# Transformer stack with varied attention, squared-ReLU MLPs and product-key experts

A Trainium2 kernel in raw Bass, and a series of changes to it. Each change is traced through the code, then its result is given.

The kernel walks a fixed `SCHEDULE` of steps on four compute engines, and each step ends in a `Phases` barrier of four increments of `phase_end`. Weight panels stream into a two-slot `ring`; TensorE multiplies them with the transposed activations in `xT` into PSUM banks, and ScalarE and VectorE evacuate those banks under counting semaphores. Attention works on pairs of heads in two alternating buffer sets, with several semaphores primed by `AHEAD` so that the first passes need no special case. In an expert step GpSimd gathers rows into `urow` and `vrow`, eight slots at a time; VectorE forms the dot products and the diagonal weights in `diag`, ScalarE applies GELU, and TensorE accumulates the weighted rows. `u_used` and `v_used` count slots consumed and so release each row buffer for its next gather.

## The inputs

The reference program's inputs, by name, type and shape:

~~~text
x: float32 [1, 256, 1024]
w_in_a: float32 [1, 1024, 3072]
lam_a: float32 [1, 4, 64]
subln_a: float32 [1, 128]
w_out_a: float32 [1, 1024, 1024]
w_kv_shared: float32 [1024, 2048]
w_q_b: float32 [1, 1024, 1024]
w_out_b: float32 [1, 1024, 1024]
rel_bias: float32 [32, 16]
ln1_g: float32 [2, 1024]
ln1_b: float32 [2, 1024]
ln2_g: float32 [2, 1024]
ln2_b: float32 [2, 1024]
w_up: float32 [2, 1024, 4096]
w_down: float32 [2, 4096, 1024]
l0_attn_norm_2: float32 [1024]
l0_w_in_2: float32 [1024, 2608]
l0_cmp_pe_k_2: float32 [4, 32, 64]
l0_cmp_w1_k_2: float32 [4, 32, 64, 128]
l0_cmp_w2_k_2: float32 [4, 128, 64]
l0_cmp_pe_v_2: float32 [4, 32, 64]
l0_cmp_w1_v_2: float32 [4, 32, 64, 128]
l0_cmp_w2_v_2: float32 [4, 128, 64]
l0_w_out_2: float32 [1024, 1024]
l0_ffn_norm_2: float32 [1024]
l0_peer_wq_2: float32 [1024, 2048]
l0_peer_keys_2: float32 [8, 2, 128, 128]
l0_peer_u_2: float32 [16384, 1024]
l0_peer_v_2: float32 [16384, 1024]
l1_attn_norm_2: float32 [1024]
l1_w_in_2: float32 [1024, 3088]
l1_f_bias_2: float32 [16]
l1_w_out_2: float32 [1024, 1024]
l1_ffn_norm_2: float32 [1024]
l1_peer_wq_2: float32 [1024, 2048]
l1_peer_keys_2: float32 [8, 2, 128, 128]
l1_peer_u_2: float32 [16384, 1024]
l1_peer_v_2: float32 [16384, 1024]
final_norm_2: float32 [1024]
~~~

## The kernel

This version passes the check below. Parts that the changes do not touch are left out, as marked.

~~~python
from contextlib import ExitStack
import math
import numpy as np
import concourse.bass as bass
from concourse import mybir
F32 = mybir.dt.float32
U32 = mybir.dt.uint32
ALU = mybir.AluOpType
ACT = mybir.ActivationFunctionType
AX = mybir.AxisListType
P = 128
SEQ = 256
TILES = SEQ // P
D = 1024
KT = D // P
D_FF = 4 * D
NC = 512
PANEL = KT * NC
HD = 64
HEADS = 16
PAIRS = HEADS // 2
ALPHA = (2 * 2) ** 0.25
LN_EPS = 1e-5
RMS_EPS = 1e-6
LAM_INIT = 0.8 - 0.6 * math.exp(0.0)
NEG = -1.0e30
LOWEST = -3.0e38
SCALE = HD ** -0.5
BUCKETS, MAX_DIST = 32, 128
GROUPS, PER_GROUP = 4, 4
CMP_BLOCK, CMP_STRIDE = 32, 16
N_CMP = (SEQ - CMP_BLOCK) // CMP_STRIDE + 1
CW = 16
CMP_KT = CMP_BLOCK * HD // P
P_HEADS, N_KEYS, TOPK = 8, 128, 16
SLOTS = P_HEADS * TOPK
RING = 8
S_COLS = P + SEQ
MLP_CH = D_FF // NC
PCOLS = 3 * D
LINE = 384
SEQUENCE = (["in0"] * 6 + ["out0"] * 2 + ["mlp0"] * 16 + ["in1"] * 6 + ["out1"] * 2 + ["mlp1"] * 16
            + ["nsa"] * 5 + ["cmp"] * 4 + ["nsa_out"] * 2 + ["wq0"] * 4
            + ["fox"] * 6 + ["fox_out"] * 2 + ["wq1"] * 4)
N_PANELS = len(SEQUENCE)
FIRST = {name: SEQUENCE.index(name) for name in SEQUENCE}
CONSTS = {"ident": P, "causal": S_COLS, "upto": TILES * SEQ, "rcos": TILES * HD, "rsin": TILES * HD,
          "cbias": TILES * CW, "cmask": TILES * CW, "bdmask": 8, "iota": TOPK}
C_AT = {}
# ... lines 50 to 53 left out
C_COLS = _at
SMALL = {"wgate": KT * 48, "w2k": GROUPS * 2 * HD, "w2v": GROUPS * HD, "pe": 2 * GROUPS * CMP_KT,
         "wf": KT * HEADS}
S_AT = {}
# ... lines 58 to 61 left out
S_COLS_SMALL = _at
Z_WORDS = 17408
def shape_constants():
    c = np.zeros((P, C_COLS), np.float32)
    def put(name, a):
        at, w = C_AT[name]
        a = np.asarray(a, np.float32).reshape(a.shape[0], -1)
        c[:a.shape[0], at:at + w] = a
# ... lines 70 to 98 left out
KIND = ["diff", "block", "selected", "window", "forget"]
VALUES = [2 * D, 2 * D, D + 3 * GROUPS * HD, D + 5 * GROUPS * HD, 2 * D]
GAIN_ROWS = [(0, 2), (2, 2), (4, 2), (6, 2), (8, 1), (9, 1), (10, 1), (11, 1), (12, 1)]
WIDTH = {"in0": 6, "out0": 2, "in1": 6, "out1": 2, "nsa": 5, "nsa_out": 2, "wq0": 4, "fox": 6, "fox_out": 2,
         "wq1": 4}
def schedule():
    def layer_norm(source):
        return [("ln_sums", source), ("roots", TILES), ("ln_apply", None)]
    def rms_norm(source):
        return [("rms_sums", source), ("roots", TILES), ("rms_apply", None)]
    def experts(layer):
        steps = rms_norm("proj") + [("turn", "xn"), ("dense", f"wq{layer}"), ("keys", layer), ("choose", None),
                                    ("gate_exp", None), ("gate_norm", None)]
        for t in range(TILES):
            steps += [("experts", TILES * layer + t), ("fold", TILES * layer + t)]
        return steps
# ... lines 115 to 130 left out
SCHEDULE = schedule()
def over(base, dims):
    return bass.AP(base.tensor, base.offset, [list(base.ap[0])] + [list(d) for d in dims])
def build(nc, x, panels, gains, consts, line_consts, rel_bias, lam, subln, small, fbias, keys, u0, v0, u1, v1, out,
          probe=None):
    lines_dram = nc.dram_tensor("bias_lines", (HEADS, P, LINE), F32).ap()
    with ExitStack() as ctx:
        def sb(name, shape, dt=F32):
            return ctx.enter_context(nc.sbuf_tensor(name, shape, dt))
        def sem(name):
            return ctx.enter_context(nc.semaphore(name))
# ... lines 142 to 168 left out
        Z = sb("Z", [P, Z_WORDS])
        ps = ctx.enter_context(nc.psum_tensor("ps", [P, 8, NC], F32))
        def const(name, parts=P):
            at, w = C_AT[name]
            return cst[0:parts, at:at + w]
        def sw(name):
            at, w = S_AT[name]
            return smallw[:, at:at + w]
# ... lines 177 to 180 left out
            def __init__(self, at=0):
                self.at = at
            def __call__(self, *dims, dt=None, parts=P):
                n = int(np.prod(dims))
                a = Z[0:parts, self.at:self.at + n]
                self.at += n
                assert self.at <= Z_WORDS
                if dt is not None:
                    a = a.bitcast(dt)
                if len(dims) > 1:
                    names = "abcde"[:len(dims)]
                    a = a.rearrange(f"p ({' '.join(names)}) -> p {' '.join(names)}",
                                    **{k: v for k, v in zip(names[1:], dims[1:])})
                return a
# ... lines 195 to 200 left out
        S = [z(2, S_COLS) for _ in range(2)]
        PT = [z(2, S_COLS) for _ in range(2)]
# ... lines 203 to 299 left out
        PRIMED = [qk_done, s_done, s_read, pt_done, o_done, o_read, pt_ready, qk_ready,
                  c_tdone, c_hid, c_blk, c_act, k_tdone, k_tready, k_sdone, k_sready, k_read, line_done, line_read]
        AHEAD = 2
        class Phases:
            def __init__(self, eng):
                self.eng, self.n = eng, 0
            def __call__(self):
                self.n += 1
                self.eng.drain().then_inc(phase_end, 1)
                self.eng.wait_ge(phase_end, 4 * self.n)
        def apart(eng, *waits):
            for s, value in waits:
                eng.wait_ge(s, value)
            eng.sem_inc(waits_passed, 1)
# ... lines 314 to 329 left out
        def _(pe):
            phase = Phases(pe)
            mm, tr = nc.tensor.matmul, nc.tensor.transpose
            def panel(first, i2, u):
                n = first + u
                pe.wait_ge(landed[n % 2], 16 * (n // 2 + 1) + i2 * 8)
                return ring[:, n % 2, :]
            def transposed(src):
                for kt in range(KT):
                    for t in range(TILES):
                        at = (kt % 2) * SEQ + t * P
                        last = tr(ps[:, 4 + kt // 2, at:at + P], src[:, t, kt * P:(kt + 1) * P], ident)
                    if kt % 2:
                        last.then_inc(xt_done, 1)
            def project(first, count, done):
                def one(i2, u):
                    w = panel(first, i2, u)
                    pe.wait_ge(proj_read, i2 * 2 + (2 * (done + u) + 2))
                    for t in range(TILES):
                        for k in range(KT):
                            last = mm(ps[:, 2 * u + t, :], xT[:, k, t * P:(t + 1) * P],
                                      w[:, k * NC:(k + 1) * NC], start=k == 0, stop=k == KT - 1)
                        if t == 0:
                            last.then_inc(proj_ready, 1)
                    last.then_inc(panel_used, 1)
# ... lines 355 to 363 left out
            def narrow(w, cols):
                for t in range(TILES):
                    for k in range(KT):
                        mm(ps[:, 4 + t, 0:cols], xT[:, k, t * P:(t + 1) * P],
                           w[:, k * cols:(k + 1) * cols], start=k == 0, stop=k == KT - 1)
            def attend(call):
                base = PAIRS * call
                vcol, kind = VALUES[call], KIND[call]
                def front(i, u):
# ... lines 373 to 379 left out
                    last.then_inc(qk_done, 1)
                    apart(pe, (qk_ready, p + (AHEAD + 1)), (s_read, p + AHEAD))
                    for m in range(2):
                        q = qkT[u][m * HD:(m + 1) * HD, 0, :]
                        k = qkT[u][m * HD:(m + 1) * HD, 1, :]
                        forget = kind == "forget"
                        last = mm(ps[:, 2 + m, 0:P], q[:, 0:P], k[:, 0:P], start=True, stop=not forget)
                        if forget:
                            mm(ps[:, 2 + m, 0:P], fstage[u][:, m, 0, :], const("upto")[:, 0:P],
                               start=False, stop=True)
                        last = mm(ps[:, 2 + m, P:S_COLS], q[:, P:SEQ], k, start=True, stop=not forget)
                        if forget:
                            mm(ps[:, 2 + m, P:S_COLS], fstage[u][:, m, 0, :], const("upto")[:, 0:SEQ],
# ... lines 393 to 401 left out
                def back(i, u):
# ... lines 403 to 408 left out
                    last.then_inc(pt_done, 1)
                    apart(pe, (pt_ready, p + (AHEAD + 1)), (o_read, p + (AHEAD - 1)))
                    wide = kind == "diff"
                    w = P if wide else HD
# ... lines 413 to 421 left out
                        last = mm(ps[:, 6 + u, at[1]:at[1] + w], PT[u][:, m, 2 * P:3 * P], v[1],
                                  start=False, stop=True)
                    last.then_inc(o_done, 1)
                front(0, 0)
                with pe.Fori(0, PAIRS // 2 - 1) as i:
                    front(i, 1)
                    back(i, 0)
                    front(i + 1, 0)
                    back(i, 1)
                n = PAIRS // 2 - 1
                front(n, 1)
                back(n, 0)
                back(n, 1)
            def mlp(layer):
                base, first = MLP_CH * layer, FIRST[f"mlp{layer}"]
                def up(j, rel, i=0):
                    slot = (first + rel) % 2
                    pe.wait_ge(landed[slot], i * 32 + 16 * ((first + rel) // 2 + 1))
                    pe.wait_ge(up_read, j + base)
                    for t in range(TILES):
                        for k in range(KT):
                            last = mm(ps[:, 4 + t, :], xT[:, k, t * P:(t + 1) * P],
                                      ring[:, slot, k * NC:(k + 1) * NC], start=k == 0, stop=k == KT - 1)
                        if t == 0:
                            last.then_inc(up_done, 1)
                    last.then_inc(panel_used, 1)
                def down(j, par, rel, i=0, start=False, stop=False):
                    slot = (first + rel) % 2
                    pe.wait_ge(hidt_ready, j + base)
                    pe.wait_ge(hid_ready, j + (base + 1))
                    for k in range(4):
                        for t in range(TILES):
                            at = (k % 2) * SEQ + t * P
                            last = tr(ps[:, 6 + k // 2, at:at + P], hb[par][:, t, k * P:(k + 1) * P], ident)
                    last.then_inc(hidt_done, 1)
                    pe.wait_ge(landed[slot], i * 32 + 16 * ((first + rel) // 2 + 1))
                    pe.wait_ge(hidt_ready, j + (base + 1))
                    for k in range(4):
                        for t in range(TILES):
                            for n in range(2):
                                at = k * D + n * NC
                                last = mm(ps[:, 2 * t + n, :], hT[par][:, k, t * P:(t + 1) * P],
                                          ring[:, slot, at:at + NC], start=start and k == 0, stop=stop and k == 3)
                    last.then_inc(panel_used, 1)
                up(0, 0)
                up(1, 1)
                down(0, 0, 2, start=True)
# ... lines 469 to 474 left out
            def bias_lines():
                with pe.Fori(0, HEADS // 2) as i:
                    for u in range(2):
                        n = i * 2 + u
                        pe.wait_ge(line_read, n + (AHEAD - 1))
                        pe.wait_ge(wide_ready, n + 1)
                        mm(ps[:, u, 0:LINE], rb_wide[u], onehot, start=True, stop=True).then_inc(line_done, 1)
            def compress():
                first = FIRST["cmp"]
                with pe.Fori(0, 2) as i:
                    for g in range(GROUPS):
# ... lines 486 to 491 left out
                        last.then_inc(c_tdone, 1)
                        w = panel(first, i * 2, g // 2)
                        pe.wait_ge(c_act, e + (AHEAD - 1))
                        pe.wait_ge(c_blk, e + (AHEAD + 1))
# ... lines 496 to 502 left out
            def place():
                for g in range(GROUPS):
                    mm(ps[:, 0, g * CW:(g + 1) * CW], sw("w2k")[:, g * P:(g + 1) * P], hidT[:, g, :],
                       start=True, stop=True)
                for g in range(GROUPS):
                    mm(ps[:, 1, g * HD:(g + 1) * HD], hv[:, g, :], sw("w2v")[:, g * HD:(g + 1) * HD],
                       start=True, stop=True)
            def key_scores(call):
                base = P_HEADS * call
                with pe.Fori(0, P_HEADS // 2) as i:
                    for u in range(2):
# ... lines 514 to 527 left out
                        last.then_inc(k_sdone, 1)
            def expert_out(tile):
                for c in range(2):
                    mm(ps[:, c, :], zero[:, :], xT[:, 0:2, :], start=True, stop=False)
                with pe.Fori(0, SLOTS // RING) as j:
                    for s in range(RING):
                        pe.wait_ge(v_landed[s], j * 16 + 16 * (tile * (SLOTS // RING) + 1))
                        pe.wait_ge(diag_ready, j * RING + (tile * SLOTS + s + 1))
                        for c in range(2):
                            last = mm(ps[:, c, :], diag[s], vrow[s][:, c * NC:(c + 1) * NC],
                                      start=False, stop=False)
                        last.then_inc(v_used, 1)
                for c in range(2):
                    mm(ps[:, c, :], zero[:, :], xT[:, 0:2, :], start=False, stop=True)
# ... lines 542 to 577 left out
        def _(act):
            phase = Phases(act)
            copy, f = nc.scalar.copy, nc.scalar.activation
            def load_gain(norm):
                row, rows = GAIN_ROWS[norm]
                src = bass.AP(gains.tensor, row * D, [[0, P], [1, rows * D]])
                act.dma_start(gain[:, norm % 2, 0:rows * D], src).then_inc(gain_landed, 16)
            def evict_turned(call):
                for b in range(KT // 2):
                    act.wait_ge(xt_done, 4 * call + b + 1)
                    copy(xT[:, 2 * b:2 * b + 2, :], ps[:, 4 + b, :].rearrange("p (a b) -> p a b", a=2))
            def evict_proj(first, count, done):
                def one(i, u):
                    for t in range(TILES):
                        if t == 0:
                            apart(act, (proj_ready, i * 2 + (done + u + 1)))
                        else:
                            apart(act, (panel_used, i * 2 + (first + u + 1)))
                        copy(pj[:, t, bass.ds(i * (2 * NC) + u * NC, NC)],
                             ps[:, 2 * u + t, :]).then_inc(proj_read, 1)
                if count >= 4:
                    with act.Fori(0, count // 2) as i:
# ... lines 600 to 608 left out
                def evict_qk(i, u):
                    p = i * 2 + (base + u)
                    act.wait_ge(s_done, p + (AHEAD - 1))
                    act.wait_ge(qk_done, p + (AHEAD + 1))
                    copy(qkT[u], ps[:, u, :].rearrange("p (a b) -> p a b", a=2)).then_inc(qk_ready, 1)
                def exps(i, u):
                    p = i * 2 + (base + u)
                    act.wait_ge(o_read, p + (AHEAD - 1))
                    act.wait_ge(max_ready, p + 1)
                    for m in range(2):
                        for t in range(TILES):
                            a = S[u][:, m, 0:P] if t == 0 else S[u][:, m, P:S_COLS]
                            c = 2 * t + m
                            last = f(a, a, ACT.Exp, bias=nmax[u][:, c:c + 1], accum_out=sums[u][:, c:c + 1])
                    last.then_inc(p_ready, 1)
                def evict_pt(i, u):
                    p = i * 2 + (base + u)
                    act.wait_ge(o_done, p + (AHEAD - 1))
                    act.wait_ge(pt_done, p + (AHEAD + 1))
                    copy(PT[u], ps[:, 4:6, 0:S_COLS]).then_inc(pt_ready, 1)
# ... lines 629 to 639 left out
            def mlp(layer):
                base, first = MLP_CH * layer, FIRST[f"mlp{layer}"]
                def hidden(j, par, rel, i=0):
                    if not isinstance(j, int) or j + base >= 2:
                        act.wait_ge(hidt_done, j + (base - 1))
                    act.wait_ge(up_done, j + (base + 1))
                    f(hb[par][:, 0, :], ps[:, 4, :], ACT.Relu)
                    act.wait_ge(panel_used, i * 4 + (first + rel + 1))
                    f(hb[par][:, 1, :], ps[:, 5, :], ACT.Relu).then_inc(up_read, 1)
                    act.drain()
                    f(hb[par], hb[par], ACT.Square).then_inc(hid_ready, 1)
# ... lines 651 to 655 left out
            def key_scores(call):
                base = P_HEADS * call
                with act.Fori(0, P_HEADS // 2) as i:
                    for u in range(2):
                        n = i * 2 + (base + u)
                        act.wait_ge(k_sdone, n + (AHEAD - 1))
                        act.wait_ge(k_tdone, n + (AHEAD + 1))
                        copy(qT[u], ps[:, u, :].rearrange("p (a b c) -> p a b c", a=2, b=TILES)).then_inc(k_tready, 1)
                        act.wait_ge(k_read, n + (AHEAD - 1))
                        act.wait_ge(k_sdone, n + (AHEAD + 1))
                        copy(ks[u], ps[:, 2 + u, :].rearrange("p (a b) -> p a b", a=2 * TILES)).then_inc(k_sready, 1)
            turns, norms, done = 0, 0, 0
            for step, arg in SCHEDULE:
# ... lines 669 to 688 left out
                elif step == "dense":
                    if arg in ("wq0", "wq1"):
                        act.dma_start(keysT.rearrange("p a b -> p (a b)"), keys[int(arg[2])]).then_inc(keys_landed, 16)
                    evict_proj(FIRST[arg], WIDTH[arg], done)
                    done += WIDTH[arg]
                    if arg in ("wq0", "wq1"):
                        act.wait_ge(keys_landed, 16 * (int(arg[2]) + 1))
                elif step == "attend":
                    attend(arg)
                elif step == "mlp":
                    mlp(arg)
                elif step == "roots":
                    f(stat[:, 0:arg], stat[:, 16:16 + arg], ACT.Sqrt)
                    if arg == TILES:
                        norms += 1
# ... lines 704 to 708 left out
                elif step == "compress":
                    with act.Fori(0, 2) as i:
                        for g in range(GROUPS):
                            e = i * GROUPS + g
                            apart(act, (c_hid, e + (AHEAD + 1)))
                            f(hidT[:, e, 0:N_CMP], ps[:, 2 + g % 2, 0:N_CMP], ACT.Gelu_apprx_tanh).then_inc(c_act, 1)
                elif step == "cmp_exp":
# ... lines 716 to 726 left out
                elif step == "experts":
                    groups = SLOTS // RING
                    with act.Fori(0, groups) as j:
                        act.wait_ge(u_used, j * RING + RING * (arg * groups + 2))
                        f(hdot[:, :], hdot[:, :], ACT.Gelu_apprx_tanh).then_inc(gelu_ready, 1)
                elif step == "store":
# ... lines 733 to 736 left out
        def _(dve):
            phase = Phases(dve)
            v = nc.vector
            def inverse_roots(n):
                r, x, y = (stat[:, k:k + n] for k in (0, 16, 32))
                v.reciprocal(y, r)
                dve.drain()
                v.tensor_tensor(r, y, y, ALU.mult)
                dve.drain()
                v.tensor_tensor(r, r, x, ALU.mult)
                dve.drain()
                v.tensor_scalar(r, r, -0.5, 1.5, ALU.mult, ALU.add)
                dve.drain()
                v.tensor_tensor(r, r, y, ALU.mult)
                dve.drain()
            def residual_norm_sums(source):
                for t in range(TILES):
                    for n in range(2):
                        a = h[:, t, n * NC:(n + 1) * NC]
                        b = pj[:, t, n * NC:(n + 1) * NC] if source == "proj" else ps[:, 2 * t + n, :]
                        v.scalar_tensor_tensor(out=a, in0=a, scalar=ALPHA, in1=b, op0=ALU.mult, op1=ALU.add)
                dve.drain()
                for t in range(TILES):
                    for n in range(2):
                        v.bn_stats(bstat[:, t, n, :], h[:, t, n * NC:(n + 1) * NC])
                dve.drain()
                for t in range(TILES):
                    v.bn_aggr(stat[:, 48 + 2 * t:50 + 2 * t], bstat[:, t, :, :].rearrange("p a b -> p (a b)"))
                dve.drain()
                v.tensor_scalar(stat[:, 16:18], over(stat[:, 49:50], [[2, 2]]), LN_EPS, None, ALU.add)
            def layer_norm_apply(norm):
                inverse_roots(TILES)
                for t in range(TILES):
                    v.tensor_scalar(h[:, t, :], h[:, t, :], stat[:, 48 + 2 * t:49 + 2 * t], stat[:, t:t + 1],
                                    ALU.subtract, ALU.mult)
                g = gain[:, norm % 2, :]
                dve.drain()
                v.tensor_tensor(h[:, :, :], h[:, :, :], over(g, [[0, TILES], [1, D]]), ALU.mult)
                dve.drain()
                v.tensor_tensor(h[:, :, :], h[:, :, :], over(g[:, D:2 * D], [[0, TILES], [1, D]]), ALU.add)
            def rms_sums(source):
                if source == "proj":
                    v.tensor_tensor(h[:, :, :], h[:, :, :], pj[:, :, 0:D], ALU.add)
                    dve.drain()
                for t in range(TILES):
                    v.tensor_tensor_reduce(out=o[:, t, :], in0=h[:, t, :], in1=h[:, t, :], scale=1.0, scalar=0.0,
                                           op0=ALU.mult, op1=ALU.add, accum_out=stat[:, t:t + 1])
                dve.drain()
                v.tensor_scalar(stat[:, 16:18], stat[:, 0:2], 1.0 / D, RMS_EPS, ALU.mult, ALU.add)
            def rms_apply(norm):
                inverse_roots(TILES)
                for t in range(TILES):
                    v.scalar_tensor_tensor(out=xn[:, t, :], in0=h[:, t, :], scalar=stat[:, t:t + 1],
                                           in1=gain[:, norm % 2, 0:D], op0=ALU.mult, op1=ALU.mult)
            def attend(call):
                base, kind = PAIRS * call, KIND[call]
                def soften(i, u):
                    p = i * 2 + (base + u)
                    apart(dve, (pt_done, p + (AHEAD - 1)), (s_done, p + (AHEAD + 1)))
                    if kind == "selected":
                        v.tensor_copy(over(cmp_s[:, 0, bass.ds(i * 4 + 2 * u, 2), :],
                                           [[HEADS * CW, TILES], [CW, 2], [1, CW]]),
                                      over(ps[:, 2, S_COLS:NC], [[CW, TILES], [NC, 2], [1, CW]]))
                    if kind in ("diff", "block"):
                        b = bias[:, bass.ds(i * 4 + 2 * u, 2), :]
                    else:
                        b = over(const("causal"), [[0, 2], [1, S_COLS]])
                    v.scalar_tensor_tensor(out=S[u], in0=ps[:, 2:4, 0:S_COLS], scalar=SCALE, in1=b,
                                           op0=ALU.mult, op1=ALU.add).then_inc(s_read, 1)
                    dve.drain()
                    v.tensor_reduce(nmax[u][:, 0:2], S[u][:, :, 0:P], AX.X, ALU.max, negate=True)
                    v.tensor_reduce(nmax[u][:, 2:4], S[u][:, :, P:S_COLS], AX.X, ALU.max,
                                    negate=True).then_inc(max_ready, 1)
                def finish(i, u):
                    p = i * 2 + (base + u)
                    dve.wait_ge(o_done, p + (AHEAD + 1))
                    v.reciprocal(fac[u][:, :], sums[u][:, :])
                    dve.drain()
                    if kind == "diff":
                        v.tensor_scalar(over(fac[u][:, 1:2], [[2, 2]]), over(fac[u][:, 1:2], [[2, 2]]),
                                        stat[:, 62:63], None, ALU.mult)
                        dve.drain()
                    if kind in ("selected", "window"):
# ... lines 820 to 824 left out
                    if kind == "diff":
# ... lines 826 to 829 left out
                        v.tensor_tensor(o[:, :, bass.ds(at, P)], over(otmp[u], [[P, TILES], [1, P]]),
                                        over(otmp[u][:, 2 * P:4 * P], [[P, TILES], [1, P]]), ALU.add).then_inc(o_read, 1)
                        return
                    src = over(ps[:, 6 + u, :], [[P, TILES], [HD, 2], [1, HD]])
                    w = over(fac[u][:, :], [[2, TILES], [1, 2], [0, HD]])
                    dst = over(o[:, 0, bass.ds(at, P)], [[D, TILES], [HD, 2], [1, HD]])
                    if kind == "window":
                        prod = over(otmp[u], [[P, TILES], [HD, 2], [1, HD]])
                        v.tensor_tensor(prod, src, w, ALU.mult)
                        dve.drain()
                        v.tensor_tensor(dst, dst, prod, ALU.add).then_inc(o_read, 1)
                    else:
                        v.tensor_tensor(dst, src, w, ALU.mult).then_inc(o_read, 1)
# ... lines 843 to 852 left out
            def mlp(layer):
                base = MLP_CH * layer
                with dve.Fori(0, MLP_CH // 2) as i:
                    for u in range(2):
                        dve.wait_ge(hidt_done, i * 2 + (base + u + 1))
                        v.tensor_copy(hT[u], ps[:, 6:8, :].rearrange("p a (b c) -> p (a b) c", b=2)).then_inc(hidt_ready, 1)
            def rotate():
                half = HD // 2
# ... lines 861 to 867 left out
                        def put(k, lo, w):
                            return over(rot[k][:, lo:lo + HD // 2], flat + [[1, w]])
# ... lines 870 to 878 left out
            def compress():
# ... lines 880 to 882 left out
                with dve.Fori(0, 2) as i:
                    for g in range(GROUPS):
# ... lines 885 to 892 left out
                        v.tensor_tensor(blk[u][:, :, 0:N_CMP], over(T2[u], [[2, CMP_KT], [CMP_STRIDE, N_CMP]]),
                                        over(pe_at, [[1, CMP_KT], [0, N_CMP]]), ALU.add).then_inc(c_blk, 1)
                        dve.drain()
            def rank(call):
                base = P_HEADS * call
                F = 2 * TILES
# ... lines 899 to 938 left out
            def choose():
# ... lines 940 to 948 left out
                for c in range(2):
                    for t in range(TILES):
# ... lines 951 to 956 left out
                        dve.drain()
                        v.tensor_reduce(pick[:, c, t, :], eq, AX.X, ALU.add)
                        dve.drain()
                v.scalar_tensor_tensor(out=experts[:, :, :], in0=pick[:, 0], scalar=float(N_KEYS), in1=pick[:, 1],
                                       op0=ALU.mult, op1=ALU.add)
                v.tensor_copy(pos_f[:, 0, :, 0:P_HEADS], over(best, [[SLOTS, TILES], [TOPK, P_HEADS]]))
                dve.drain()
                v.tensor_tensor(best, best, over(pos_f[:, 0], [[SLOTS, TILES], [1, P_HEADS], [0, TOPK]]), ALU.subtract)
            def gate_norm():
                v.tensor_reduce(pos_f[:, 0, :, 0:P_HEADS], best, AX.X, ALU.add)
                dve.drain()
                v.reciprocal(pos_f[:, 1, :, 0:P_HEADS], pos_f[:, 0, :, 0:P_HEADS])
                dve.drain()
                v.tensor_tensor(over(gate_w[:, :, :], [[SLOTS, TILES], [TOPK, P_HEADS], [1, TOPK]]), best,
                                over(pos_f[:, 1], [[SLOTS, TILES], [1, P_HEADS], [0, TOPK]]), ALU.mult)
            def expert_in(tile):
                t, groups = tile % TILES, SLOTS // RING
                with dve.Fori(0, groups) as j:
                    for s in range(RING):
                        dve.wait_ge(u_landed[s], j * 16 + 16 * (tile * groups + 1))
                        v.tensor_tensor_reduce(out=urow[s], in0=urow[s], in1=xn[:, t, :], scale=1.0, scalar=0.0,
                                               op0=ALU.mult, op1=ALU.add, accum_out=hdot[:, s:s + 1]).then_inc(u_used, 1)
                    apart(dve, (gelu_ready, j + (tile * groups + 1)))
                    v.tensor_tensor(wslot[:, :], hdot[:, :], gate_w[:, t, bass.ds(j * RING, RING)], ALU.mult)
                    dve.drain()
                    dve.wait_ge(v_used, j * RING + RING * (tile * groups + 1))
                    for s in range(RING):
                        v.tensor_scalar(diag[s], ident, wslot[:, s:s + 1], None, ALU.mult).then_inc(diag_ready, 1)
                    dve.drain()
            norms = 0
            for step, arg in SCHEDULE:
                if step == "setup":
                    v.memset(zero[:, :], 0.0)
                    for s in PRIMED:
                        v.memset(stat[:, 0:1], 0.0).then_inc(s, AHEAD)
                        dve.drain()
                    for s, n in ((proj_read, 2 * AHEAD), (u_used, RING), (v_used, RING)):
                        v.memset(stat[:, 0:1], 0.0).then_inc(s, n)
                        dve.drain()
                elif step == "lines":
                    for k in range(2):
                        a = lam_row[:, 2 * k * HD:(2 * k + 1) * HD]
                        v.tensor_tensor_reduce(out=a, in0=a, in1=lam_row[:, (2 * k + 1) * HD:(2 * k + 2) * HD],
                                               scale=1.0, scalar=0.0, op0=ALU.mult, op1=ALU.add,
                                               accum_out=stat[:, 60 + k:61 + k])
                    with dve.Fori(0, HEADS // 2) as i:
                        for u in range(2):
                            dve.wait_ge(line_done, i * 2 + (u + AHEAD + 1))
                            v.tensor_tensor(lines[:, i * 2 + u, :], ps[:, u, 0:LINE], linemask,
                                            ALU.add).then_inc(line_read, 1)
                elif step == "lambda":
                    v.tensor_tensor(stat[:, 62:63], stat[:, 61:62], stat[:, 60:61], ALU.subtract)
                    dve.drain()
                    v.tensor_scalar(stat[:, 62:63], stat[:, 62:63], -LAM_INIT, None, ALU.add)
                elif step == "attend":
                    attend(arg)
                elif step == "head_sums":
                    sq = pj[:, :, 0:D]
                    v.tensor_tensor(sq, o[:, :, :], o[:, :, :], ALU.mult)
                    dve.drain()
                    v.tensor_reduce(over(stat[:, 0:16], [[8, TILES], [1, 8]]),
                                    over(pj[:, 0, :], [[PCOLS, TILES], [2 * HD, 8], [1, 2 * HD]]), AX.X, ALU.add)
                    dve.drain()
                    v.tensor_scalar(stat[:, 16:32], stat[:, 0:16], 1.0 / (2 * HD), LN_EPS, ALU.mult, ALU.add)
                elif step == "head_apply":
                    inverse_roots(16)
                    v.tensor_scalar(stat[:, 0:16], stat[:, 0:16], 1.0 - LAM_INIT, None, ALU.mult)
                    dve.drain()
                    heads = over(o[:, 0, :], [[2 * HD, 16], [1, 2 * HD]])
                    v.tensor_tensor(heads, heads, over(stat[:, 0:16], [[1, 16], [0, 2 * HD]]), ALU.mult)
                    dve.drain()
                    v.tensor_tensor(heads, heads, over(subln_row[:, :], [[0, 16], [1, 2 * HD]]), ALU.mult)
# ... lines 1029 to 1065 left out
                elif step == "cmp_norm":
# ... lines 1067 to 1073 left out
                    dve.drain()
                    v.reciprocal(zf[:, 1], zf[:, 0])
                    dve.drain()
                    v.tensor_tensor(zf[:, 0], zf[:, 1], gates[:, :, 0:HEADS], ALU.mult)
                    dve.drain()
                    v.tensor_tensor(cmp_s, cmp_s, over(zf[:, 0], [[HEADS, TILES], [1, HEADS], [0, CW]]), ALU.mult)
                elif step == "cmp_add":
                    for t in range(TILES):
                        for c in range(2):
                            a = o[:, t, c * NC:(c + 1) * NC]
                            v.tensor_tensor(a, ps[:, 4 + 2 * t + c, :], a, ALU.add)
                elif step == "forget_in":
                    v.tensor_tensor(zf[:, 0], ps[:, 4:6, 0:HEADS], over(fb_row[:, :], [[0, TILES], [1, HEADS]]), ALU.add)
                    dve.drain()
                    v.tensor_scalar(zf[:, 1], zf[:, 0], -1.0, None, ALU.mult)
# ... lines 1089 to 1104 left out
                elif step == "fold":
                    for c in range(2):
                        a = h[:, arg % TILES, c * NC:(c + 1) * NC]
                        v.tensor_tensor(a, ps[:, c, :], a, ALU.add)
                phase()
        @block.gpsimd
        def _(pool):
            phase = Phases(pool)
            g = nc.gpsimd
            def stage_pairs(call):
                base, kind = PAIRS * call, KIND[call]
                with pool.Fori(0, PAIRS // 2) as i:
                    for u in range(2):
                        p = i * 2 + (base + u)
                        apart(pool, (s_done, p + (AHEAD - 1)))
                        if kind == "forget":
                            g.tensor_copy(fstage[u], over(logf8[:, 0, bass.ds(i * 4 + 2 * u, 2)],
                                                          [[1, 2], [HEADS, TILES], [0, P]]))
                        if kind == "selected":
                            g.tensor_copy(over(kcstage[u], [[1, 1], [1, CW]]), kcT[:, bass.ds(i, 1), :])
                        g.tensor_copy(stage[u][:, :, 0, :], pj[:, :, bass.ds(i * (2 * P) + u * P, P)])
                        if kind in ("selected", "window"):
                            at = i * HD + (D + (2 if kind == "selected" else 4) * GROUPS * HD)
                            last = g.tensor_copy(over(stage[u][:, 0, 1, :], [[2 * P, TILES], [HD, 2], [1, HD]]),
                                                 over(pj[:, 0, bass.ds(at, HD)], [[PCOLS, TILES], [0, 2], [1, HD]]))
                        else:
                            last = g.tensor_copy(stage[u][:, :, 1, :], pj[:, :, bass.ds(i * (2 * P) + (D + u * P), P)])
                        last.then_inc(staged, 1)
            def gather(tile):
                t, groups = tile % TILES, SLOTS // RING
                tu, tv = (u0, v0) if tile < TILES else (u1, v1)
                with pool.Fori(0, groups // 2) as i:
                    for b in range(2):
                        n = i * 2 + (tile * groups + b)
                        apart(pool, (v_used, n * RING))
                        g.tensor_copy(idx[b][:, :], experts[:, t, bass.ds(i * (2 * RING) + b * RING, RING)])\
                            .then_inc(idx_ready, 1)
                        pool.wait_ge(idx_ready, n + 1)
                        for table, rows, used, there in ((tu, urow, u_used, u_landed), (tv, vrow, v_used, v_landed)):
                            for s in range(RING):
                                apart(pool, (used, n * RING + (s + 1)))
                                g.indirect_dma_start(out=rows[s], out_offset=None, in_=table,
                                                     in_offset=bass.IndirectOffsetOnAxis(ap=idx[b][:, s:s + 1], axis=0))\
                                    .then_inc(there[s], 16)
            for step, arg in SCHEDULE:
                if step == "lines":
                    with pool.Fori(0, HEADS // 2) as i:
                        for u in range(2):
                            apart(pool, (line_done, i * 2 + (u + AHEAD - 1)))
                            g.tensor_copy(rb_wide[u], over(rb[:, bass.ds(i * 2 + u, 1)], [[0, P]])).then_inc(wide_ready, 1)
                elif step == "attend":
                    stage_pairs(arg)
                elif step == "rotate":
                    g.memset(hidT, 0.0)
                elif step == "compress":
                    with pool.Fori(0, 2) as i:
                        for k in range(GROUPS):
                            u = k % 2
                            e = i * GROUPS + k
                            apart(pool, (c_tdone, e + (AHEAD - 1)))
                            g.tensor_copy(over(cstage[u], [[P, TILES], [HD, 2], [1, HD]]),
                                          over(pj[:, 0, bass.ds(i * (GROUPS * HD) + (D + k * HD), HD)],
                                               [[PCOLS, TILES], [0, 2], [1, HD]])).then_inc(c_staged, 1)
                elif step == "keys":
                    base = P_HEADS * arg
                    with pool.Fori(0, P_HEADS // 2) as i:
                        for u in range(2):
                            n = i * 2 + (base + u)
                            apart(pool, (k_tdone, n + (AHEAD - 1)))
                            g.tensor_copy(qs[u], pj[:, :, bass.ds(i * (4 * P) + u * 2 * P, 2 * P)]).then_inc(k_staged, 1)
                elif step == "experts":
                    gather(arg)
                phase()
def kernel(**inputs):
# ... lines 1179 to 1181 left out
    def panels_of(w, step=NC):
        r, c = w.shape
        return w.reshape(r // P, P, c // step, step).transpose(2, 1, 0, 3).reshape(c // step, P, -1)
    def down_of(w):
        return w.reshape(MLP_CH, 4, P, D).transpose(0, 2, 1, 3).reshape(MLP_CH, P, -1)
    def cmp_of(w):
        w = w.reshape(2, 2, CMP_KT, P, P)
        return w.transpose(0, 3, 1, 2, 4).reshape(2, P, -1)
# ... lines 1190 to 1210 left out
    def pe_of(pe):
        return pe.reshape(GROUPS, CMP_KT, P).transpose(2, 0, 1).reshape(P, -1)
# ... lines 1213 to 1228 left out
    args = {k: nc.dram_tensor(k, v.shape, mybir.dt.from_np(v.dtype), kind="ExternalInput").ap()
            for k, v in arrays.items()}
    args["out"] = nc.dram_tensor("out", (SEQ, D), F32, kind="ExternalOutput").ap()
# ... lines 1232 to 1235 left out
~~~

## The check

Each version is built for the chip and then run in the instruction-level simulator with its race detector on. The run must end, and the outputs must be finite and agree with the reference within bounds. A version can fail by a data race (a PSUM bank conflict among them), a semaphore race, a deadlock, NaN or inf, wrong values, a read of memory that it has not written, or a refusal by the build. The simulator fills memory that was never written with NaN and refuses most reads of bytes that still belong to an earlier tile.

## Change 1, to the kernel above

~~~diff
--- before.py
+++ after.py
@@ -437,7 +437,8 @@
                 def up(j, rel, i=0):
                     slot = (first + rel) % 2
                     pe.wait_ge(landed[slot], i * 32 + 16 * ((first + rel) // 2 + 1))
-                    pe.wait_ge(up_read, j + base)
+                    if not isinstance(j, int) or j + base > 0:
+                        pe.wait_ge(up_read, j + base)
                     for t in range(TILES):
                         for k in range(KT):
                             last = mm(ps[:, 4 + t, :], xT[:, k, t * P:(t + 1) * P],
@@ -447,7 +448,8 @@
                     last.then_inc(panel_used, 1)
                 def down(j, par, rel, i=0, start=False, stop=False):
                     slot = (first + rel) % 2
-                    pe.wait_ge(hidt_ready, j + base)
+                    if not isinstance(j, int) or j + base > 0:
+                        pe.wait_ge(hidt_ready, j + base)
                     pe.wait_ge(hid_ready, j + (base + 1))
                     for k in range(4):
                         for t in range(TILES):
@@ -979,7 +981,7 @@
                     apart(dve, (gelu_ready, j + (tile * groups + 1)))
                     v.tensor_tensor(wslot[:, :], hdot[:, :], gate_w[:, t, bass.ds(j * RING, RING)], ALU.mult)
                     dve.drain()
-                    dve.wait_ge(v_used, j * RING + RING * (tile * groups + 1))
+                    dve.wait_ge(v_used, j * RING + RING * (tile * groups + 2))
                     for s in range(RING):
                         v.tensor_scalar(diag[s], ident, wslot[:, s:s + 1], None, ALU.mult).then_inc(diag_ready, 1)
                     dve.drain()
@@ -990,7 +992,7 @@
                     for s in PRIMED:
                         v.memset(stat[:, 0:1], 0.0).then_inc(s, AHEAD)
                         dve.drain()
-                    for s, n in ((proj_read, 2 * AHEAD), (u_used, RING), (v_used, RING)):
+                    for s, n in ((proj_read, 2 * AHEAD), (u_used, RING), (v_used, 2 * RING)):
                         v.memset(stat[:, 0:1], 0.0).then_inc(s, n)
                         dve.drain()
                 elif step == "lines":
@@ -1136,13 +1138,14 @@
                 with pool.Fori(0, groups // 2) as i:
                     for b in range(2):
                         n = i * 2 + (tile * groups + b)
-                        apart(pool, (v_used, n * RING))
+                        apart(pool, (v_used, n * RING + RING))
                         g.tensor_copy(idx[b][:, :], experts[:, t, bass.ds(i * (2 * RING) + b * RING, RING)])\
                             .then_inc(idx_ready, 1)
                         pool.wait_ge(idx_ready, n + 1)
-                        for table, rows, used, there in ((tu, urow, u_used, u_landed), (tv, vrow, v_used, v_landed)):
+                        for table, rows, used, there, first in ((tu, urow, u_used, u_landed, 1),
+                                                                (tv, vrow, v_used, v_landed, RING + 1)):
                             for s in range(RING):
-                                apart(pool, (used, n * RING + (s + 1)))
+                                apart(pool, (used, n * RING + (s + first)))
                                 g.indirect_dma_start(out=rows[s], out_offset=None, in_=table,
                                                      in_offset=bass.IndirectOffsetOnAxis(ap=idx[b][:, s:s + 1], axis=0))\
                                     .then_inc(there[s], 16)
~~~

The change guards the `up_read` and `hidt_ready` waits in `up` and `down` so the first is not emitted at count zero, primes `v_used` with `2 * RING`, and adds `RING` to its waits. Two things are to be checked: whether every `v_used` wait still corresponds to the same consumption of `vrow` and `diag`, and whether the first `up` and `down` need no wait on those semaphores.

`expert_out` adds one to `v_used` per slot, on the second of the two matmuls that read `vrow[s]` and `diag[s]`. Number the groups n = `tile * groups + j`; `RING` is 8. Primed with 16, the semaphore reads 16 plus the slots consumed. The `diag` wait asks for 8n + 16, which is 8n slots: groups 0 to n - 1 whole. A `vrow` gather asks for 8n + s + 9, which is slot s of group n - 1. The `idx` wait asks for 8n + 8, which is every group through n - 2. Against 8 primed and values 8 lower, these are the same consumptions, and group 0 needs 16, 9 to 16 and 8, all covered by the priming.

The guard drops a wait only when `j` is a Python int and `j + base` is 0: `up(0, 0)` and `down(0, 0, 2, start=True)` of layer 0. A wait for at least zero holds at any count, so it ordered nothing, and no earlier chunk exists. Layer 1 has `base` 8 and keeps its waits, as do calls whose `j` is a loop value.

Verdict: it passes the check.

Result: the version passed the check.

## Change 2, on top of change 1

~~~diff
--- before.py
+++ after.py
@@ -1138,7 +1138,7 @@
                 with pool.Fori(0, groups // 2) as i:
                     for b in range(2):
                         n = i * 2 + (tile * groups + b)
-                        apart(pool, (v_used, n * RING + RING))
+                        apart(pool, (v_used, n * RING))
                         g.tensor_copy(idx[b][:, :], experts[:, t, bass.ds(i * (2 * RING) + b * RING, RING)])\
                             .then_inc(idx_ready, 1)
                         pool.wait_ge(idx_ready, n + 1)
~~~

The change lowers the `v_used` wait before `gather` writes `idx[b]` from `n * RING + RING` to `n * RING`. Two things are to be checked: whether every gather of group `n - 2` has finished reading `idx[b]` before the `tensor_copy` rewrites it, and whether the remaining `u_used` and `v_used` waits on the pool queue order each refill of `urow` and `vrow` after its last use.

With 16 primed, the lowered wait at 8n asks only for groups through n - 3, while `idx[b]` was last read by group n - 2. The copy also stands behind group n - 1's gather waits on the same GpSimd stream. The last of these, at s = 7, asks `v_used` for 8(n - 1) + 7 + 9 = 8n + 8, which is 8(n - 1) slots: groups through n - 2. The last `urow` gather of that group asks `u_used` for 8(n - 1) + 8 = 8n, and with 8 primed that is again every group through n - 2. TensorE consumes a row only after `v_landed[s]`, and VectorE only after `u_landed[s]`, so all sixteen gathers of group n - 2 have landed before the copy. Groups 0 and 1 have no predecessor in their `idx` buffer.

A refill of `urow[s]` waits for `u_used` at 8n + s + 1, which over 8 primed is the reduction of slot s in group n - 1. A refill of `vrow[s]` waits for 8n + s + 9, which over 16 primed is the same slot's second matmul. Each has its own last use ahead of it.

Verdict: it passes the check.

Result: the version passed the check.

## Change 3, on top of change 1

~~~diff
--- before.py
+++ after.py
@@ -992,7 +992,7 @@
                     for s in PRIMED:
                         v.memset(stat[:, 0:1], 0.0).then_inc(s, AHEAD)
                         dve.drain()
-                    for s, n in ((proj_read, 2 * AHEAD), (u_used, RING), (v_used, 2 * RING)):
+                    for s, n in ((proj_read, 2 * AHEAD), (u_used, RING), (v_used, RING)):
                         v.memset(stat[:, 0:1], 0.0).then_inc(s, n)
                         dve.drain()
                 elif step == "lines":
~~~

The change primes `v_used` in the setup step with `RING` instead of `2 * RING`, leaving every wait on it as it was. Two things are to be checked: whether the first `vrow` gathers in `gather` can have their `v_used` waits met, and whether the `v_used` wait before `expert_in` writes `diag` can be met by increments that do not themselves depend on that write.

`v_used` now starts at 8, and `expert_out` adds one per slot consumed. In group 0, GpSimd's wait before `idx[b]` asks for 8 and passes, and the `urow` gathers ask `u_used` for 1 to 8 against 8 primed. The first `vrow` gather asks `v_used` for 0 + 0 + 9 = 9. The ninth count is the slot 0 matmul, and TensorE reaches it only after `v_landed[0]` is 16. That 16 comes from the held gather. GpSimd waits for TensorE and TensorE for GpSimd, with `v_used` at 8 and `v_landed[0]` at 0.

VectorE's wait before `diag` asks for 0 + 8 * 2 = 16, so all eight slots of group 0 must be consumed. Each of those matmuls waits for `diag_ready` at s + 1, which the `diag` writes behind this wait would add. This is a second circle, between VectorE and TensorE. TensorE meets the first one earlier, because its `v_landed[s]` wait is printed ahead of its `diag_ready` wait. Neither circle can open.

Verdict: it deadlocks.

Result: the version deadlocked.

~~~text
DeadlockException: Deadlock detected!
simulate(): machine quiescent with 14 timeline(s) still parked — deadlock:
  Core 0: PE waits for PL, PL waits for PE.
  The program has branches, so an instruction said to be still to come may never run.
  Core 0: PE is stuck at I-7740 (FusedRegOps, just before kernel.py:539): v_landed0 (Sem154) is 0 and must be >= 16. PL I-6551 (DMACopy, kernel.py:1149) would add 16, but comes 2 instructions after I-6548, where PL is stuck; 7 more instructions would add to it.
  Core 0
~~~
